# A change to a kernel

A Trainium2 kernel in raw Bass. Each change is traced through the code before it is run; then its result is given, and at the end why.

## The inputs

From the reference program:

~~~python
D_MODEL = 1024
BATCH = 1
SEQ = 256
DEPTH = 2
N_MIXERS = 4
EPS = 1e-6
MACARON_W = 0.5
D_FF = 2816
ROPE_BASE = 10000.0
REL_BUCKETS = 32
REL_MAX_DIST = 128
MLA_HEADS = 16
MLA_Q_RANK = 384
MLA_KV_RANK = 256
MLA_NOPE = 64
MLA_ROPE = 32
MLA_V = 64
MLA_Q_BLOCK = 128
RWKV_HEAD = 64
RWKV_HEADS = D_MODEL // RWKV_HEAD
RWKV_DECAY_LORA = 64
RWKV_A_LORA = 64
RWKV_GATE_LORA = 160
RWKV_GN_EPS = 64e-5
MOBA_HEADS = 16
MOBA_HEAD_DIM = D_MODEL // MOBA_HEADS
MOBA_BLOCK = 256
MOBA_TOPK = 3
MOBA_Q_CHUNK = 32
RET_HEADS = 4
RET_DK = D_MODEL // RET_HEADS
RET_DV = 2 * D_MODEL // RET_HEADS
RET_CHUNK = 128
RET_GN_EPS = 1e-5
DEPTH_2 = 1
CTX_LEN = 256
GRID_W = 64
MIX_WIDTH = D_MODEL
HY_WIDTH = MIX_WIDTH // 2
HG_WIDTH = MIX_WIDTH - HY_WIDTH
HG_HEADS = 4
HG_HEAD_DIM = HG_WIDTH // HG_HEADS
HY_ORDER = 2
HY_SHORT = 3
HY_BANDS = 16
HY_POS_DIM = 2 * HY_BANDS + 1
HY_FILTER_HIDDEN = 64
HY_DECAY_TARGET = 1e-2
HY_FAST_DECAY = 0.3
HY_SLOW_DECAY = 1.5
HY_WINDOW_SHIFT = 0.05
def setup_inputs(seed=0):
    out = dict(first_inputs(seed))
    for name, value in second_inputs(seed + 1).items():
        if name != "x":
            out[name + "_2"] = value
    return out
def setup_inputs(seed=0):
    import zlib
    import numpy as np
    out = dict(_drawn_inputs(seed))
    spreads = {}
    factors = {'mla_q_norm': 4.717,
     'rwkv_wd1': 4.492,
     'rwkv_wd2': 4.583,
     'rwkv_a0': 3.289,
     'rwkv_gn_b': 6.034,
     'ctx_2': 8.0,
     'c_ctx_2': 8.0,
     'norm1_g_2': 2.968,
     'hy_conv_b_2': 6.742,
     'hy_pos_b1_2': 3.593,
     'hy_freq1_2': 8.0,
     'hy_freq2_2': 8.0,
     'hy_norm_g_2': 4.83,
     'hg_lb_2': 6.098,
     'hg_norm_g_2': 6.924,
     'norm2_g_2': 5.123}
    for name, (base, spread) in spreads.items():
        noise = np.random.default_rng([zlib.crc32(name.encode()), seed]).standard_normal(out[name].shape)
        drawn = base * np.exp(spread * noise) if base else spread * noise
        out[name] = jnp.asarray(drawn.astype(out[name].dtype))
    for name, factor in factors.items():
        out[name] = (out[name] * factor).astype(out[name].dtype)
    return out
~~~

## The kernel

This version passes the check below. Parts that the changes do not touch are left out, as marked.

~~~python
from contextlib import ExitStack
import numpy as np
import concourse.bass as bass
from concourse import mybir
P = 128
D = 1024
KT = D // P
T = 256
TT = T // P
FF = 2816
FG = 256
NG = FF // FG
# ... lines 13 to 16 left out
EPS = 1e-6
HEADS = 16
NOPE, ROPE = 64, 32
QK = NOPE + ROPE
HD = 64
# ... lines 22 to 33 left out
SEQ_MOE = 52
PER_EXPERT = 24
ADA_FIRST = 2
N_MODS = 72 + 72 + 48
# ... lines 38 to 43 left out
def layout(sizes):
    at, out = 0, {}
# ... lines 46 to 121 left out
    first, last = np.log(1e-2) / 1.5, np.log(1e-2) / 0.3
    deltas = np.abs(np.linspace(first, last, HYW, dtype=np.float32))
    window = np.exp(-pos[:, None].astype(np.float64) * deltas[None, :]) + 0.05
    both = np.stack([window, window], 1)
# ... lines 126 to 148 left out
def lay_out(i):
# ... lines 150 to 174 left out
    out["c_rows"] = np.broadcast_to(np.concatenate([np.asarray(i[k]).reshape(1, D) for k in ("c", "c_2", "c_ctx_2")], 1),
                                    (P, 3 * D))
    ada = np.concatenate([np.asarray(i["ada_w"])[0].T, np.asarray(i["ada_w"])[1].T, np.asarray(i["ada_w_2"])[0].T])
    out["ada"] = ada.reshape(-1, 2, P, D).transpose(0, 2, 1, 3).reshape(-1, P, 2 * D)
# ... lines 179 to 181 left out
    out["ffn_down"] = np.asarray(i["ffn_w_out"]).reshape(NFFN * NG, 2, P, D).transpose(0, 2, 1, 3).reshape(NFFN * NG, P, SLOT)
# ... lines 183 to 188 left out
    ukv = np.concatenate([ukv[:, :, :NOPE].reshape(256, D), ukv[:, :, NOPE:].reshape(256, D)], 1)
# ... lines 190 to 192 left out
    low[0, :, :D] = k_major(dw)
    low[0, :64, D:] = np.asarray(i["rwkv_wd2"])[0]
    low[1, :, :KT * 160] = k_major(np.asarray(i["rwkv_wg1"])[0])
    low[2, :64, :D] = np.asarray(i["rwkv_wa2"])[0]
    low[2, :, D:] = np.asarray(i["rwkv_wg2"])[0][:P]
    low[3, :32, :D] = np.asarray(i["rwkv_wg2"])[0][P:]
# ... lines 199 to 204 left out
    out["w2"] = np.asarray(i["exp_w2_2"])[0].reshape(NE * 8, 2, P, D)
# ... lines 206 to 212 left out
def build(nc, a, out):
    with ExitStack() as ctx:
# ... lines 215 to 217 left out
        def sem(name):
            if name not in sems:
                sems[name] = ctx.enter_context(nc.semaphore(name))
            return sems[name]
# ... lines 222 to 227 left out
        mods = sb("mods", N_MODS)
        cmods = sb("cmods", 16)
        dots = sb("dots", 16)
        coef = sb("coef", 64)
        rstd = sb("rstd", T)
# ... lines 233 to 239 left out
        ADA0 = FFN0 - NADA * SLOT - 3 * D
        gate_w, up_w, down_w = (arena[:, FFN0 + i * SLOT:FFN0 + (i + 1) * SLOT] for i in range(3))
        c_rows = arena[:, FFN0 - 3 * D:FFN0]
        ps = ctx.enter_context(nc.psum_tensor("ps", [P, 8, 512], F32))
        def v(name, i=0, n=1):
            o, _ = VEC[name]
            return vec[:, o + i:o + i + n]
        def k(name, i=0, n=None):
            o, m = CON[name]
            return con[:, o + i:o + i + (m if n is None else n)]
# ... lines 250 to 254 left out
        x3, h3, sq3 = (tiles(t[:, :]) for t in (xT, hT, sq))
        gate3, up3 = tiles(gate_w[:, :], FG), tiles(up_w[:, :], FG)
        down3 = tiles(down_w[:, :], D)
        sil3, hid3 = tiles(sil[:, :]), tiles(hid[:, :])
        ident, ones, blk = k("ident"), k("ones"), k("blk")
# ... lines 260 to 262 left out
        def ada_slot(j):
            return tiles(ar(ADA0 + j * SLOT, SLOT), D)
        def acc(m):
            return ps[:, 2 + m // 2, (m % 2) * T:(m % 2 + 1) * T]
        def half(bank, m):
            return ps[:, bank + m // 2, (m % 2) * T:(m % 2 + 1) * T]
        def bc(ap, n):
            return ap.unsqueeze(2).to_broadcast([ap.shape[0], ap.shape[1], n])
        def bcm(ap, n):
            return ap.unsqueeze(1).to_broadcast([ap.shape[0], n, ap.shape[1]])
        m_c = tiles(ar(0, 6 * T))
        m_q = tiles(ar(1536, HEADS * T))
        m_k = tiles(ar(5632, HEADS * T))
        m_v = tiles(ar(9728, TT * D), D)
# ... lines 277 to 282 left out
        m_o = h3
# ... lines 284 to 335 left out
        ctx3 = tiles(ar(B1 + 6144, 2048))
        hc3 = tiles(ar(B1 + 17408, 2048))
        mix3 = h3
# ... lines 339 to 344 left out
        e_h = tiles(ar(0, TT * D), D)
# ... lines 346 to 363 left out
        o_row = tiles(ar(23024, TT * D), D)
# ... lines 365 to 391 left out
        def _(sp):
            for dst, name in ((con, "con"), (vec, "vec"), (xT, "xT")):
                sp.dma_start(dst[:, :], a[name]).then_inc(sem("start_landed"), 16)
            sp.dma_start(c_rows, a["c_rows"]).then_inc(sem("start_landed"), 16)
            def ada_round(r, wait):
                for j in range(NADA):
                    if wait:
                        sp.wait_ge(sem("ada_used"), 4 * r - 3 + j)
                    sp.dma_start(ada_slot(j).rearrange("p a b -> p (a b)"), a["ada"][4 * r + j, :, :]) \
                        .then_inc(sem(f"ada_landed{j}"), 16)
            def ffn(n):
                with sp.Fori(0, NG) as g:
                    t = g + NG * n
                    sp.wait_ge(sem("gate_used"), t + 1)
                    sp.dma_start(gate_w[:, :], a["ffn_gate"][t, :, :]).then_inc(sem("gate_landed"), 16)
                    sp.wait_ge(sem("gate_up_ready"), 2 * t + 1)
                    sp.dma_start(up_w[:, :], a["ffn_up"][t, :, :]).then_inc(sem("up_landed"), 16)
                    sp.wait_ge(sem("down_used"), t + 1)
                    sp.dma_start(down_w[:, :], a["ffn_down"][t, :, :]).then_inc(sem("down_landed"), 16)
                    if n < 2:
                        ada_round(t + ADA_FIRST, True)
            def load(seq):
                if seq >= NRING:
                    name, n = slot_done(seq - NRING)
                    sp.wait_ge(sem(name), n)
                sp.dma_start(slot(seq), a["ring_w"][seq, :, :]).then_inc(sem(f"ring_landed{seq % NRING}"), 16)
            def expert_load(e, j):
                dst = slot(SEQ_MOE + j)
                if j < 8:
                    d = sp.dma_start(dst, a["w1"][8 * e + j, :, :])
                elif j < 16:
                    d = sp.dma_start(dst, a["w3"][8 * e + (j - 8), :, :])
                else:
                    d = sp.dma_start(tiles(dst, D), a["w2"][8 * e + (j - 16), :, :, :].rearrange("t p n -> p t n"))
# ... lines 426 to 430 left out
                load(seq)
            ffn(1)
# ... lines 433 to 439 stand in the diff
            for seq in range(SEQ_B2, SEQ_B2 + NRING):
                load(seq)
            sp.wait_ge(sem("filter_done"), 2)
            sp.dma_start(ctx3.rearrange("p a b -> p (a b)"), a["ctxT"]).then_inc(sem("ctx_landed"), 16)
            for seq in range(SEQ_B2 + NRING, SEQ_MOE):
                load(seq)
# ... lines 446 to 452 stand in the diff
                    sp.wait_ge(sem("moe_slot"), PER_EXPERT * e + (j - NRING + 1))
                    expert_load(e, j)
                for j in range(NRING):
                    sp.wait_ge(sem("moe_slot"), PER_EXPERT * e + (PER_EXPERT - NRING + j + 1))
                    expert_load(e + 1, j)
            for j in range(NRING, PER_EXPERT):
                sp.wait_ge(sem("moe_slot"), PER_EXPERT * (NE - 1) + j - NRING + 1)
                expert_load(NE - 1, j)
            sp.wait_ge(sem("row_ready"), 1)
            sp.dma_start(out.rearrange("(t p) n -> p t n", p=P), o_row).then_inc(sem("out_stored"), 16)
            sp.wait_ge(sem("out_stored"), 16)
        @block.tensor
        def _(pe):
            mm, tr = nc.tensor.matmul, nc.tensor.transpose
# ... lines 467 to 476 stand in the diff
                    if b < len(signals):
# ... lines 478 to 493 stand in the diff
                            last.then_inc(sem("gate_used"), 1)
                        else:
                            pe.wait_ge(sem("up_landed"), 16 * t + 16)
                        for kt in range(KT):
                            last = mm(ps[:, ft, T:2 * T], up3[:, kt, ft * P:(ft + 1) * P], h3[:, kt, :],
# ... lines 499 to 501 left out
                    for ft in range(2):
                        pe.wait_ge(sem("hid_ready"), 2 * t + ft + 1)
                        for m in range(KT):
                            last = mm(acc(m), down3[:, ft, m * P:(m + 1) * P], hid3[:, ft, :],
                                      start=False, stop=True, skip_group_check=True)
                    last.then_inc(sem("down_used"), 1)
            def k_outer(out_of, seq0, rhs3, done):
                for kt in range(KT):
                    if kt % 2 == 0:
                        landed(seq0 + kt // 2)
                    for m in range(KT):
                        last = mm(out_of(m), slot(seq0 + kt // 2)[:, (kt % 2) * D + m * P:(kt % 2) * D + (m + 1) * P],
                                  rhs3[:, kt, :], start=(kt == 0 and m % 2 == 0), stop=kt == KT - 1,
                                  skip_group_check=True)
# ... lines 516 to 526 stand in the diff
                pe.wait_ge(sem("mla_c"), 4)
                for o, k0, k1 in ((0, 0, 3), (T, 3, 5)):
                    for kt in range(k0, k1):
                        last = mm(ps[:, 3, o:o + T], ones, sq3[:, kt, :], start=kt == k0, stop=kt == k1 - 1)
# ... lines 531 to 550 left out
                for i in range(4):
                    tt, hb = i // 2, i % 2
                    for kt in range(2):
                        last = mm(ps[:, 4 + i, :], m_c[:, 3 + kt, tt * P:(tt + 1) * P],
                                  slot(6 + kt)[:, D + hb * 512:D + (hb + 1) * 512], start=kt == 0, stop=kt == 1)
# ... lines 556 to 593 left out
                k_outer(acc, 8, m_o, "proj_slot")
# ... lines 595 to 600 left out
            def rwkv():
# ... lines 602 to 617 left out
                for m in range(KT):
                    last = mm(half(0, m), slot(12)[0:64, D + m * P:D + (m + 1) * P], hid3[0:64, 0, :], start=True, stop=True)
# ... lines 620 to 629 left out
                for m in range(KT):
                    mm(half(0, m), slot(14)[:, D + m * P:D + (m + 1) * P], sil3[:, 0, :], start=True, stop=False)
# ... lines 632 to 651 left out
                for p, (name, left, right) in enumerate(c_first):
                    for c in range(NCH):
                        cut = slice(c * CH, (c + 1) * CH)
                        if p >= 2:
                            n = {2: 0, 3: 1, 5: 2, 7: 3}.get(p)
                            if n is None:
# ... lines 658 to 660 left out
                        heads((4 * p + c) % 8, left[:, :, cut], k("i64") if right is None else right[:, :, cut]) \
# ... lines 662 to 702 left out
                            pe.wait_ge(sem("rw_y"), c - 2)
                        heads(5 + (c - 1) % 2, c_ab[c - 1], k("i64")).then_inc(sem("rw_out"), 1)
                pe.wait_ge(sem("rwkv_y"), 1)
# ... lines 706 to 712 stand in the diff
                mm(ps[0:64, 1, 0:T], f_pos[0:64, 64:128], f_in[0:64, 0, 0:T], start=True, stop=True) \
                    .then_inc(sem("filter_mm"), 1)
                pe.wait_ge(sem("filter_sin"), 2)
# ... lines 716 to 719 left out
                for o in range(2):
                    pe.wait_ge(sem("filter_abs"), o + 1)
                    for n in range(4):
                        last = mm(ps[:, o, :], ones, sq[:, n * HYW:(n + 1) * HYW], start=n == 0, stop=n == 3)
                    last.then_inc(sem("filter_l1"), 1)
                cos, sin, cosq = bigt("cos", T), bigt("sin", T), bigt("cosq", P)
                for o in range(2):
# ... lines 727 to 729 left out
                    for ft in range(2):
                        for tt in range(TT):
                            mm(ps[:, 2 + ft, :], cos[:, tt, ft * P:(ft + 1) * P], f_sum[:, tt, :], start=tt == 0, stop=tt == 1)
                        for tt in range(TT):
                            mm(ps[:, 4 + ft, :], sin[:, tt, ft * P:(ft + 1) * P], f_dif[:, tt, :], start=tt == 0, stop=tt == 1)
                    for tt in range(TT):
# ... lines 736 to 745 stand in the diff
                        pe.wait_ge(sem("b2_evac"), u - 6)
                    w = tiles(slot(SEQ_B2 + s), 256)
                    for j in range(2):
                        o = ps[:, u % 7, j * T:(j + 1) * T]
                        for kt in range(KT):
                            if what == "i":
                                last = mm(o, src[:, kt, j * P:(j + 1) * P], w[:, kt, :], start=kt == 0, stop=kt == KT - 1)
                            else:
                                last = mm(o, w[:, kt, j * P:(j + 1) * P], src[:, kt, :], start=kt == 0, stop=kt == KT - 1)
                    last.then_inc(sem("b2_unit"), 1)
            def hgrn():
# ... lines 757 to 808 left out
                for b in range(2):
                    last = mm(ps[:, 4 + b, :], ones, sq[:, b * 512:(b + 1) * 512], start=True, stop=True)
                last.then_inc(sem("hg_out"), 1)
            def hyena():
# ... lines 813 to 819 left out
                for o in range(2):
# ... lines 821 to 824 left out
                    for ft in range(2):
                        for b, table in ((0, cos), (2, sinq)):
                            for tt in range(TT):
                                u = y_t[:, tt, 0:HYW] if o == 0 else y_z[:, tt, :]
                                last = mm(ps[:, b + ft, :], table[:, tt, ft * P:(ft + 1) * P], u, start=tt == 0, stop=tt == 1)
# ... lines 830 to 841 left out
                    last.then_inc(sem("hy_back"), 1)
                pe.wait_ge(sem("hy_mixed"), 4)
# ... lines 844 to 852 stand in the diff
                    for kt in range(KT):
                        last = mm(ps[:, 4, tt * NE:(tt + 1) * NE], h3[:, kt, tt * P:(tt + 1) * P], v("rw", kt * NE, NE),
# ... lines 855 to 879 left out
            def experts():
                open_banks(4)
                with pe.Fori(0, NE) as e:
# ... lines 883 to 899 left out
                    for j in range(8):
                        w = weights(16 + j)
                        for t2 in range(2):
                            n, i = (2 * j + t2) // 4, (2 * j + t2) % 4
                            for nn in range(2):
                                q = 64 * nn + 32 * t2
                                last = mm(ps[q:q + 32, 3, :], e_hT[:, i, 32 * n:32 * n + 32],
                                          w[:, t2 * D + nn * 512:t2 * D + (nn + 1) * 512],
# ... lines 908 to 919 left out
            norm(0)
            ffn(0, 1)
            norm(1)
            mla()
            norm(2)
            ffn(1, 3)
            norm(3)
            ffn(2, 4)
            norm(4)
            rwkv()
            norm(5)
            ffn(3, 6)
            filters()
            norm(6)
            norm(7)
            norm(8)
            b2_in()
            hgrn()
            hyena()
            norm(9)
# ... lines 940 to 948 stand in the diff
        def _(act):
            f = nc.scalar.activation
            def copy(dst, src):
                return f(dst, src, ACT.Copy)
            def two(ap):
                return ap.rearrange("p b (h t) -> p (b h) t", t=T)
            n_root = [0]
            def root(buf):
# ... lines 957 to 970 stand in the diff
                    for ft in range(2):
                        act.wait_ge(sem("gate_up_ready"), 2 * t + ft + 2)
                        f(sil3[:, ft, :], ps[:, ft, 0:T], ACT.Silu).then_inc(sem("silu_ready"), 1)
            def mla():
# ... lines 975 to 979 left out
                f(sq3[:, 0:5, :], m_c[:, 0:5, :], ACT.Square).then_inc(sem("mla_c"), 1)
# ... lines 981 to 990 left out
                for b in range(4):
# ... lines 992 to 995 left out
                    for hh in range(4):
                        f(m_p0[:, hh, :], ps[:, s, hh * P:(hh + 1) * P], ACT.Exp, bias=st[:, 8 + hh:9 + hh],
                          scale=QK ** -0.5, accum_out=st[:, 16 + hh:17 + hh]).then_inc(sem("mla_exp"), 1)
                        f(m_p1[:, hh, :], half(s + 1, hh), ACT.Exp, bias=st[:, 12 + hh:13 + hh],
                          scale=QK ** -0.5, accum_out=st[:, 20 + hh:21 + hh]).then_inc(sem("mla_exp"), 1)
# ... lines 1001 to 1007 left out
            def rwkv():
# ... lines 1009 to 1016 left out
                for n, (dst, bias) in enumerate(((r_w, "w0"), (r_a, "a0"))):
                    act.wait_ge(sem("rwkv_low2"), n + 1)
                    for m in range(KT):
                        last = f(dst[:, m, :], half(0, m), ACT.Sigmoid, bias=v(bias, m))
# ... lines 1021 to 1028 left out
                for m in range(KT):
                    last = f(r_x[:, m, :], half(0, m), ACT.Copy, scale=v("k_k", m))
# ... lines 1031 to 1034 left out
                f(sq3, r_x, ACT.Square).then_inc(sem("rwkv_kk2"), 1)
                root(sq3)
# ... lines 1037 to 1039 left out
                f(r_e2, r_g, ACT.Exp, scale=-1.0).then_inc(sem("rwkv_E"), 1)
                act.wait_ge(sem("rwkv_Gp"), 1)
                f(r_e3, r_w, ACT.Exp).then_inc(sem("rwkv_E"), 1)
                for p, (name, left, right) in enumerate(c_first):
                    if right is None:
# ... lines 1045 to 1074 left out
            def b2_in():
                for u, (s, what, context) in enumerate(B2_UNITS):
                    act.wait_ge(sem("b2_unit"), u + 1)
                    src = ps[:, u % 7, :]
                    src2 = src.rearrange("p (h t) -> p h t", t=T)
# ... lines 1080 to 1092 left out
            def hgrn():
# ... lines 1094 to 1104 left out
                f(sq3[:, 0:4, :], g_F[:, 0], ACT.Square).then_inc(sem("hg_os"), 1)
                root(g_F[:, 1])
            def hyena():
                act.wait_ge(sem("hg_mixed"), 1)
                for m in range(12):
                    f(y_c[:, m, :], hy_p[:, m, :], ACT.Identity, scale=v("conv_w", 12 + m), bias=v("conv_b", m)) \
# ... lines 1111 to 1115 left out
                for tt in range(TT):
                    f(sq[:, tt * HYW:(tt + 1) * HYW], y_m[:, tt, :], ACT.Square, accum_out=small[:, 208 + tt:209 + tt]) \
                        .then_inc(sem("hy_square"), 1)
                root(small[:, 208:210])
                for m in range(4):
                    act.wait_ge(sem("hy_back"), m + 1)
                    f(mix3[:, m, :], ps[:, m, 0:T], ACT.Copy, scale=v("hy_norm_g", m)).then_inc(sem("hy_mixed"), 1)
# ... lines 1123 to 1135 left out
            def experts():
                with act.Fori(0, NE) as e:
                    act.wait_ge(sem("moe_slot"), PER_EXPERT * e + 8)
                    f(e_s, ps[:, 0, :], ACT.Silu).then_inc(sem("moe_silu"), 1)
                    act.wait_ge(sem("moe_turned"), e + 1)
                    copy(e_hT, ps[:, 2, :].rearrange("p (i c) -> p i c", c=P)).then_inc(sem("moe_hT"), 1)
                    act.wait_ge(sem("moe_slot"), PER_EXPERT * e + PER_EXPERT)
# ... lines 1143 to 1170 stand in the diff
            act.wait_ge(sem("row_turned"), 1)
            copy(o_row, ps[:, 0:4, :].rearrange("p (t b) c -> p t (b c)", t=TT)).then_inc(sem("row_ready"), 1)
# ... lines 1173 to 1179 stand in the diff
        @block.vector
        def _(dve):
            n_order = [0]
            def done(ins):
                n_order[0] += 1
                ins.then_inc(sem("dve_order"), 1)
                dve.wait_ge(sem("dve_order"), n_order[0])
            tt_, ts, stt, cp = (nc.vector.tensor_tensor, nc.vector.tensor_scalar, nc.vector.scalar_tensor_tensor,
# ... lines 1188 to 1191 left out
            n_root = [0]
            def inverse_root(ins, buf):
                n_root[0] += 1
# ... lines 1195 to 1219 stand in the diff
                                                   1.0, 0.0, ALU.mult, ALU.add, dots[:, col:col + 1]).then_inc(sem(done_sem), 1)
                dve.wait_ge(sem("ada_kept"), r)
                for j in range(NADA):
                    dve.wait_ge(sem(f"ada_landed{j}"), 16 * r + 16)
                    w = ada_slot(j)
                    if context:
                        dve.wait_ge(sem("ada_context"), 9 * (r - 18) + 2 * j)
                        for i in range(2):
                            dot(w[:, i, :], 2, 8 + 2 * j + i, i, ar(0, 2 * D), "ada_context")
# ... lines 1229 to 1234 left out
                cp(mods[:, bass.ds(8 * r, 8)], dots[:, 0:8]).then_inc(sem("ada_kept"), 1)
                if context:
                    dve.wait_ge(sem("ada_context"), 9 * (r - 18) + 8)
                    cp(cmods[:, bass.ds(8 * (r - 18), 8)], dots[:, 8:16]).then_inc(sem("ada_context"), 1)
            def hidden(t):
                for ft in range(2):
                    dve.wait_ge(sem("silu_ready"), 2 * t + ft + 1)
                    tt_(hid3[:, ft, :], sil3[:, ft, :], ps[:, ft, T:2 * T], ALU.mult).then_inc(sem("hid_ready"), 1)
            def ffn(n):
                for lo, hi, row, context in {0: [(0, NG, 0, False)], 1: [(0, 5, 0, False), (5, 7, 1, True), (7, NG, 1, False)]} \
# ... lines 1245 to 1250 left out
                    with dve.Fori(lo, hi) as g:
                        t = g + NG * n
                        hidden(t)
                        if row is not None:
# ... lines 1255 to 1257 left out
            def ada_bias(lo, hi, kept):
                dve.wait_ge(sem("ada_kept"), kept)
                done(tt_(mods[:, lo:hi], mods[:, lo:hi], v("ada_b", lo, hi - lo), ALU.add))
# ... lines 1261 to 1263 left out
            def mla():
                dve.wait_ge(sem("mla_in"), 7)
                r2 = m_rope
                done(ts(r2[:, 0, :], ps[:, 3, 0:T], 1.0 / 384, EPS, ALU.mult, ALU.add))
                inverse_root(ts(r2[:, 1, :], ps[:, 3, T:2 * T], 1.0 / 256, EPS, ALU.mult, ALU.add), r2)
                for m in range(5):
                    g = v("q_norm", m) if m < 3 else v("kv_norm", m - 3)
                    last = stt(out=m_c[:, m, :], in0=m_c[:, m, :], scalar=g, in1=r2[:, 0 if m < 3 else 1, :],
# ... lines 1272 to 1278 left out
                cp(m_k[64:96, 1:HEADS, :], bcm(m_k[64:96, 0, :], HEADS - 1)).then_inc(sem("mla_k_rope"), 1)
                for b in range(8):
                    dve.wait_ge(sem("mla_q"), b + 1)
                    q, src = m_q[:, 2 * b:2 * b + 2, :], ps[:, b, :].rearrange("p (h t) -> p h t", t=T)
                    done(tt_(q[64:96], src[64:96], bcm(rope[64:96, :], 2), ALU.mult))
                    done(tt_(m_rope[64:96], src[96:128], bcm(rope[96:128, :], 2), ALU.mult))
# ... lines 1285 to 1289 left out
                for b in range(4):
# ... lines 1291 to 1293 left out
                    done(tt_(s0, s0, bcm(k("causal"), 4), ALU.add))
                    done(tt_(s1[:, :, P:T], s1[:, :, P:T], bcm(k("causal"), 4), ALU.add))
                    done(red(st[:, 0:4], s0, AXX, ALU.max))
                    done(red(st[:, 4:8], s1, AXX, ALU.max))
                    ts(st[:, 8:16], st[:, 0:8], -(QK ** -0.5), None, ALU.mult).then_inc(sem("mla_max"), 1)
# ... lines 1299 to 1302 left out
                    dve.wait_ge(sem("mla_turned"), b + 1)
                    cp(m_t1, s0).then_inc(sem("mla_t1"), 1)
# ... lines 1305 to 1311 stand in the diff
                for n, part in enumerate((3, 4, 5, 0, 1, 2)):
                    dst = r_b if n % 2 else r_g
# ... lines 1314 to 1319 left out
                    for m in range(KT):
                        last = stt(out=dst[:, m, :], in0=r_x[:, m, :], scalar=v("mu", 8 * part + m), in1=h3[:, m, :],
# ... lines 1322 to 1324 left out
                done(ts(r_w, r_w, -float(np.exp(-0.5)), None, ALU.mult))
                dve.wait_ge(sem("rwkv_rkv"), 2)
                for m in range(KT):
                    last = ts(r_g[:, m, :], r_a[:, m, :], -1.0, v("k_a", m), ALU.add, ALU.mult)
                done(last)
                done(stt(out=r_k, in0=r_g, scalar=1.0, in1=r_k, op0=ALU.add, op1=ALU.mult))
                dve.wait_ge(sem("rwkv_rkv"), 3)
                for m in range(KT):
                    last = stt(out=r_b[:, m, :], in0=r_r[:, m, :], scalar=v("r_k", m), in1=r_k[:, m, :],
# ... lines 1334 to 1342 left out
                ts(sq3, two(ps[:, 0:4, :]), 1e-24, None, ALU.max).then_inc(sem("root_in"), 1)
                dve.wait_ge(sem("root_out"), n_root[0])
                nc.vector.reciprocal(sq3, sq3)
# ... lines 1346 to 1350 left out
                done(tt_(r_x, r_x, sq3, ALU.mult))
                done(tt_(r_a, r_a, r_x, ALU.mult))
                dve.wait_ge(sem("rwkv_E"), 3)
                stt(out=r_x, in0=r_x, scalar=-1.0, in1=r_e3, op0=ALU.mult, op1=ALU.mult)
# ... lines 1355 to 1359 left out
                for p, (name, left, right) in enumerate(c_first):
                    if right is not None:
                        for c in range(NCH):
                            src = heads((4 * p + c) % 8)
                            n += 1
                            dve.wait_ge(sem("rw_first"), 4 * p + c + 1)
                            if name == "m":
                                nc.vector.copy_predicated(c_t[c], bcm(low[:, 0:HD], KT), src).then_inc(sem("rw_first_d"), 1)
                                dve.wait_ge(sem("rw_first_d"), n)
                                nc.vector.copy_predicated(c_tt[c], bcm(up[:, 0:HD], KT), c_ab[c]).then_inc(sem("rw_T"), 1)
                            else:
                                dst = {"ab": c_ab, "ak": c_ak, "rb": c_rb, "rk": c_rk}[name][c]
                                tt_(dst, src, bcm(k("before" if name in ("ab", "ak") else "upto"), KT), ALU.mult) \
                                    .then_inc(sem("rw_first_d"), 1)
                for lev in range(1, 6):
                    for c in range(NCH):
                        dve.wait_ge(sem("rw_Z"), 4 * (lev - 1) + c + 1)
                        dve.wait_ge(sem("rw_T"), 4 * (lev - 1) + c + 1)
                        at = slice(lev * HD, (lev + 1) * HD)
                        if lev < 5:
                            nc.vector.copy_predicated(c_t[c], bcm(low[:, at], KT), heads(c))
                        nc.vector.copy_predicated(c_tt[c], bcm(up[:, at], KT), heads(4 + c)).then_inc(sem("rw_T"), 1)
                for c in range(NCH):
# ... lines 1383 to 1392 left out
                    done(ts(st[:, 0:8], st[:, 0:8], 1.0 / HD, None, ALU.mult))
# ... lines 1394 to 1396 left out
                    inverse_root(ts(st[:, 8:16], st[:, 8:16], 1.0 / HD, GN_EPS, ALU.mult, ALU.add), st[:, 8:16])
# ... lines 1398 to 1404 left out
            def filters():
# ... lines 1406 to 1419 left out
                for n, (b, fr) in enumerate((("pos_b1", "freq1"), ("pos_b2", "freq2"))):
# ... lines 1421 to 1426 left out
                    ts(arg, arg, 3.1415925, -3.1415925, ALU.min, ALU.max).then_inc(sem("filter_arg"), 1)
# ... lines 1428 to 1435 left out
                for o in range(2):
# ... lines 1437 to 1439 left out
                    rn, bias = f_rn[:, o, :], f_bias[:, o, :]
# ... lines 1441 to 1444 left out
                    tt_(f_B[o], ps[:, 4:6, :], bcm(rn, 2), ALU.mult).then_inc(sem("filter_done"), 1)
# ... lines 1446 to 1453 left out
            def hgrn():
# ... lines 1455 to 1467 left out
                ts(g_q, g_q, float(P) ** -0.5, None, ALU.mult).then_inc(sem("hg_gates"), 1)
# ... lines 1469 to 1472 left out
                for lev in range(NLEV + 2):
# ... lines 1474 to 1497 left out
                    if lev <= NLEV:
                        dve.wait_ge(sem("hg_level"), lev + 1)
                        for d in range(2):
                            for tt in range(TT):
                                src = ps[:, 4 * (lev % 2) + 2 * d + tt, :].rearrange("p (h s) -> p h s", s=P)
# ... lines 1503 to 1510 left out
                inverse_root(ts(r, two(ps[:, 4:6, :]), 1.0 / P, EPS, ALU.mult, ALU.add), r)
                done(stt(out=o, in0=o, scalar=v("hg_norm_g"), in1=r, op0=ALU.mult, op1=ALU.mult))
                tt_(mix3[:, 4:8, :], o, g_g, ALU.mult).then_inc(sem("hg_mixed"), 1)
            def hyena():
                rows = T // GRID
                for m in range(12):
# ... lines 1517 to 1519 left out
                    done(stt(out=y[:, :, 1:GRID], in0=p_[:, :, 0:GRID - 1], scalar=v("conv_w", m), in1=y[:, :, 1:GRID],
                             op0=ALU.mult, op1=ALU.add))
                    last = stt(out=y[:, :, 0:GRID - 1], in0=p_[:, :, 1:GRID], scalar=v("conv_w", 24 + m),
                               in1=y[:, :, 0:GRID - 1], op0=ALU.mult, op1=ALU.add)
                last.then_inc(sem("hy_conv"), 1)
                for o in range(2):
                    dve.wait_ge(sem("hy_u"), o + 1)
                    tmp = sq[:, 1024:1536]
                    for ft in range(2):
                        uc, us = ps[:, ft, :], ps[:, 2 + ft, :]
                        A, B, Dd = f_A[o][:, ft, :], f_B[o][:, ft, :], (f_D[o] if ft == 0 else f_A[o][:, 1, :])
                        done(tt_(y_cc[:, ft, :], uc, A, ALU.mult))
                        done(tt_(tmp, us, B, ALU.mult))
                        done(tt_(y_cc[:, ft, :], y_cc[:, ft, :], tmp, ALU.subtract))
                        done(tt_(y_ss[:, ft, :], uc, B, ALU.mult))
                        done(tt_(tmp, us, Dd, ALU.mult))
                        last = tt_(y_ss[:, ft, :], y_ss[:, ft, :], tmp, ALU.add)
# ... lines 1537 to 1542 left out
                inverse_root(ts(small[:, 208:210], small[:, 208:210], 1.0 / HYW, EPS, ALU.mult, ALU.add), small[:, 208:210])
                tt_(y_m, y_m, bc(small[:, 208:210], HYW), ALU.mult).then_inc(sem("hy_normed"), 1)
            def routing():
# ... lines 1546 to 1556 left out
                for tt in range(TT):
                    done(tt_(e_diag[:, tt * NE:(tt + 1) * NE, :], bcm(ident, NE), bc(e_aff[:, tt, :], P), ALU.mult))
                dve.wait_ge(sem("early_landed"), 16)
                before = n_order[0]
                for e in range(NE):
# ... lines 1562 to 1564 left out
                    for tt in range(TT):
                        cmp = e_cmp[:, 4 * (e % 2) + 2 * tt:4 * (e % 2) + 2 * tt + 2, :]
                        stt(out=cmp[:, 0, :], in0=half(0, e), scalar=e_aff[:, tt, e:e + 1], in1=unit, op0=ALU.is_gt,
                            op1=ALU.mult, accum_out=e_rank[:, tt, e:e + 1])
                        last = stt(out=cmp[:, 1, :], in0=half(0, e), scalar=e_aff[:, tt, e:e + 1], in1=e_early[:, tt, :],
# ... lines 1570 to 1574 left out
                for tt in range(TT):
                    done(tt_(e_sel[:, tt], bcm(k("iota"), NE), bc(e_rank[:, tt, :], CAP), ALU.is_equal))
# ... lines 1577 to 1582 left out
            def experts():
                def tokens(at):
                    cp(e_xe, e_x[:, :, at]).then_inc(sem("moe_x"), 1)
# ... lines 1586 to 1596 left out
                gated(NE - 1)
            def site(layer, s):
                return 72 * layer + 24 * s
# ... lines 1600 to 1606 stand in the diff
            ada_bias(0, 16, ADA_FIRST)
            modulated(0, 0, 0, 0.5)
            with dve.Fori(0, NG) as g:
# ... lines 1610 to 1615 left out
            modulated(1, 0, 1, 1.0)
# ... lines 1617 to 1619 left out
            modulated(2, 0, 2, 0.5)
# ... lines 1621 to 1624 left out
            done(tt_(cmods[:, :], cmods[:, :], v("ada_b", 144, 16), ALU.add))
            modulated(3, 1, 0, 0.5)
            gate_of(site(1, 0) + 16, 0.5)
            ffn(2)
            modulated(4, 1, 1, 1.0)
# ... lines 1630 to 1632 left out
            modulated(5, 1, 2, 0.5)
            gate_of(site(1, 2) + 16, 0.5)
            ffn(3)
# ... lines 1636 to 1656 stand in the diff
    import concourse.bacc as bacc
    from concourse.bass_utils import run_bass_kernel_spmd
    laid = lay_out(inputs)
# ... lines 1660 to 1664 left out
    out = nc.dram_tensor("out_0", (T, D), F32, kind="ExternalOutput").ap()
    build(nc, args, out)
    r = run_bass_kernel_spmd(nc, [arrays], core_ids=[0])
    return r.results[0]["out_0"].reshape(1, T, D)
~~~

## The check

Each version is built for the chip and then run in the instruction-level simulator with its race detector on. The run must end, and the outputs must be finite and agree with the reference within bounds. A version can fail by a data race, a semaphore race, a deadlock, NaN or inf, wrong values, a read of memory that it has not written, or a refusal by the build. The simulator fills memory that was never written with NaN and refuses most reads of bytes that still belong to an earlier tile. The race detector takes semaphore waits and drains, with what follows from them, as order. Queue order serves between TensorE's matmuls and transposes, except in the row-tile case below; on another engine it does not order a compute instruction's write after an earlier compute instruction's read, whatever the distance. It also counts as data races, when nothing orders them, two engines on one PSUM bank and 32-partition quadrant, reads included; two matmuls from different row tiles of one tiling mode into one bank and quadrant; and two Pool instructions in which different Q7 cores both read or both write the same 16 partitions, the cores being counted from each operand's start partition. A wait on an engine's compute instruction covers its earlier compute instructions. Most reads of SBUF or PSUM bytes last written under another tensor's name are refused, padding included.

## Change 1, to the kernel above

~~~diff
--- before.py
+++ after.py
@@ -433,7 +433,7 @@
             ffn(2)
             for seq in range(SEQ_RWKV, SEQ_B2):
                 load(seq)
-            sp.wait_ge(sem("x_ready"), 5)
+            sp.wait_ge(sem("x_ready"), 5 * KT)
             for dst, name in ((big, "big"), (f_win, "win"), (f_pos, "pos_w"), (f_bias.rearrange("p a b -> p (a b)"), "hy_bias")):
                 sp.dma_start(dst, a[name]).then_inc(sem("filter_landed"), 16)
             ffn(3)
@@ -446,7 +446,7 @@
             for j in range(NRING):
                 sp.wait_ge(sem("proj_slot"), 8 + j + 1)
                 expert_load(0, j)
-            sp.wait_ge(sem("x_ready"), 8)
+            sp.wait_ge(sem("x_ready"), 8 * KT)
             sp.dma_start(e_early.rearrange("p a b -> p (a b)"), a["earlier"]).then_inc(sem("early_landed"), 16)
             with sp.Fori(0, NE - 1) as e:
                 for j in range(NRING, PER_EXPERT):
@@ -467,10 +467,12 @@
             def landed(seq):
                 pe.wait_ge(sem(f"ring_landed{seq % NRING}"), 16 * (seq // NRING + 1))
             def norm(i):
-                pe.wait_ge(sem("squares"), i + 1)
                 for kt in range(KT):
+                    pe.wait_ge(sem("squares"), 4 * i + kt // 2 + 1)
                     last = mm(ps[:, 7, 0:T], ones, sq3[:, kt, :], start=kt == 0, stop=kt == KT - 1)
                 last.then_inc(sem("norm_sum"), 1)
+            def h_part(i, kt):
+                pe.wait_ge(sem("h_ready"), KT * (i - 1) + kt + 1)
             def open_banks(b0, signals=()):
                 for b in range(4):
                     mm_ = mm(ps[:, b0 + b, :], zeros[:, 0:P], zeros[:, :], start=True, stop=False, skip_group_check=True)
@@ -478,16 +480,16 @@
                         mm_.then_inc(sem(signals[b]), 1)
             def ffn(n, ready):
                 if n > 0:
-                    pe.wait_ge(sem("h_ready"), ready)
+                    h_part(ready, 0)
                     open_banks(2)
-                else:
-                    pe.wait_ge(sem("h_ready"), ready)
                 with pe.Fori(0, NG) as g:
                     t = g + NG * n
                     for ft in range(2):
                         if ft == 0:
                             pe.wait_ge(sem("gate_landed"), 16 * t + 16)
                         for kt in range(KT):
+                            if ft == 0:
+                                h_part(ready, kt)
                             last = mm(ps[:, ft, 0:T], gate3[:, kt, ft * P:(ft + 1) * P], h3[:, kt, :],
                                       start=kt == 0, stop=kt == KT - 1)
                         if ft == 1:
@@ -516,11 +518,12 @@
                     if kt % 2 == 1:
                         last.then_inc(sem(done), 1)
             def mla():
-                pe.wait_ge(sem("h_ready"), 2)
                 for s in range(3):
                     landed(s)
                 for m in range(6):
                     for kt in range(KT):
+                        if m == 0:
+                            h_part(2, kt)
                         last = mm(half(0, m), ring[:, kt * 768 + m * P:kt * 768 + (m + 1) * P], h3[:, kt, :],
                                   start=kt == 0, stop=kt == KT - 1)
                     last.then_inc(sem("mla_in"), 1)
@@ -706,7 +709,7 @@
                 k_outer(acc, 28, r_w, "proj_slot")
             def filters():
                 pe.wait_ge(sem("filter_landed"), 64)
-                pe.wait_ge(sem("x_ready"), 6)
+                pe.wait_ge(sem("x_ready"), 6 * KT)
                 zT = f_win[0:33, WIN["zT"][0]:WIN["zT"][0] + T]
                 mm(ps[0:64, 0, 0:T], f_pos[0:33, 0:64], zT, start=True, stop=True).then_inc(sem("filter_mm"), 1)
                 pe.wait_ge(sem("filter_sin"), 1)
@@ -736,10 +739,10 @@
                         last = mm(ps[:, 6, :], cosq[:, tt, :], f_sum[:, tt, :], start=tt == 0, stop=tt == 1)
                     last.then_inc(sem("filter_freq"), 1)
             def b2_in():
-                pe.wait_ge(sem("h_ready"), 7)
+                h_part(7, KT - 1)
                 for u, (s, what, context) in enumerate(B2_UNITS):
                     if context:
-                        pe.wait_ge(sem("h_ready"), 8)
+                        h_part(8, KT - 1)
                     src = hc3 if context else h3
                     landed(SEQ_B2 + s)
                     if u >= 7:
@@ -844,9 +847,9 @@
                 pe.wait_ge(sem("hg_mixed"), 1)
                 k_outer(acc, 48, mix3, "proj_slot")
             def routing():
-                pe.wait_ge(sem("h_ready"), 9)
                 for tt in range(TT):
                     for kt in range(KT):
+                        h_part(9, kt)
                         last = tr(ps[:, 2 * tt + kt // 4, (kt % 4) * P:(kt % 4 + 1) * P], h3[:, kt, tt * P:(tt + 1) * P], ident)
                 last.then_inc(sem("e_turned"), 1)
                 for tt in range(TT):
@@ -940,9 +943,9 @@
             routing()
             experts()
             norm(10)
-            pe.wait_ge(sem("h_ready"), 10)
             for tt in range(TT):
                 for kt in range(KT):
+                    h_part(10, kt)
                     last = tr(ps[:, 2 * tt + kt // 4, (kt % 4) * P:(kt % 4 + 1) * P], h3[:, kt, tt * P:(tt + 1) * P], ident)
             last.then_inc(sem("row_turned"), 1)
         @block.scalar
@@ -957,14 +960,23 @@
                 n_root[0] += 1
                 act.wait_ge(sem("root_in"), n_root[0])
                 f(buf, buf, ACT.Sqrt).then_inc(sem("root_out"), 1)
-            def squares(i, src):
+            n_shift = [0]
+            def norm(i, ready, src=x3, dst=h3, shift=None):
                 if i >= 1:
                     act.wait_ge(sem("norm_sum"), i)
-                f(sq3, src, ACT.Square).then_inc(sem("squares"), 1)
+                for b in range(4):
+                    if ready is not None:
+                        act.wait_ge(sem("x_ready"), KT * (ready - 1) + 2 * b + 2)
+                    f(sq3[:, 2 * b:2 * b + 2, :], src[:, 2 * b:2 * b + 2, :], ACT.Square).then_inc(sem("squares"), 1)
                 root(rstd[:, :])
-            def norm(i, ready):
-                act.wait_ge(sem("x_ready"), ready)
-                squares(i, x3)
+                if shift is not None:
+                    for m in range(KT):
+                        act.wait_ge(sem("h_scaled"), KT * n_shift[0] + m + 1)
+                        f(dst[:, m, :], dst[:, m, :], ACT.Identity, bias=shift[:, m:m + 1]).then_inc(sem("h_ready"), 1)
+                    n_shift[0] += 1
+            def modulated(i, ready, layer, s):
+                at = 72 * layer + 24 * s
+                norm(i, ready, shift=mods[:, at:at + 8])
             def ffn(n):
                 with act.Fori(0, NG) as g:
                     t = g + NG * n
@@ -1143,28 +1155,28 @@
                     copy(e_y, ps[:, 3, :]).then_inc(sem("moe_y"), 1)
             act.wait_ge(sem("start_landed"), 64)
             f(c_rows, c_rows, ACT.Silu).then_inc(sem("c_ready"), 1)
-            squares(0, x3)
+            modulated(0, None, 0, 0)
             ffn(0)
-            norm(1, 1)
+            modulated(1, 1, 0, 1)
             mla()
-            norm(2, 2)
+            modulated(2, 2, 0, 2)
             ffn(1)
-            norm(3, 3)
+            modulated(3, 3, 1, 0)
             ffn(2)
-            norm(4, 4)
+            modulated(4, 4, 1, 1)
             rwkv()
-            norm(5, 5)
+            modulated(5, 5, 1, 2)
             ffn(3)
             filters()
             act.wait_ge(sem("filter_done"), 2)
             norm(6, 6)
-            norm(7, 7)
+            norm(7, 7, shift=mods[:, 144:152])
             act.wait_ge(sem("ctx_landed"), 16)
-            squares(8, ctx3)
+            norm(8, None, ctx3, hc3, shift=cmods[:, 0:8])
             b2_in()
             hgrn()
             hyena()
-            norm(9, 8)
+            norm(9, 8, shift=mods[:, 144 + 24:144 + 32])
             routing()
             experts()
             norm(10, 9)
@@ -1173,7 +1185,7 @@
         @block.gpsimd
         def _(pool):
             nc.gpsimd.memset(zeros[:, :], 0.0).then_inc(sem("zeros"), 1)
-            pool.wait_ge(sem("h_ready"), 5)
+            pool.wait_ge(sem("h_ready"), 5 * KT)
             for c in range(NCH):
                 for buf in (c_t[c], c_tt[c]):
                     nc.gpsimd.tensor_copy(buf, bcm(k("i64"), KT)).then_inc(sem("rw_ident"), 1)
@@ -1195,25 +1207,20 @@
                 ins.then_inc(sem("root_in"), 1)
                 dve.wait_ge(sem("root_out"), n_root[0])
                 done(nc.vector.reciprocal(buf, buf))
-            def norm(i, src, dst, scale, shift=None, name="h_ready"):
+            def norm(i, src, dst, scale, name="h_scaled"):
                 dve.wait_ge(sem("norm_sum"), i + 1)
                 inverse_root(ts(rstd[:, :], ps[:, 7, 0:T], 1.0 / D, EPS, ALU.mult, ALU.add), rstd[:, :])
-                done(tt_(dst, src, bcm(rstd[:, :], KT), ALU.mult))
                 for m in range(KT):
-                    if shift is None:
-                        last = ts(dst[:, m, :], dst[:, m, :], scale[:, m:m + 1], None, ALU.mult)
-                    else:
-                        last = ts(dst[:, m, :], dst[:, m, :], scale[:, m:m + 1], shift[:, m:m + 1], ALU.mult, ALU.add)
-                last.then_inc(sem(name), 1)
+                    stt(out=dst[:, m, :], in0=src[:, m, :], scalar=scale[:, m:m + 1], in1=rstd[:, :], op0=ALU.mult, op1=ALU.mult) \
+                        .then_inc(sem(name), 1)
             def scale_of(at, g, src=mods, to=0):
                 done(stt(out=coef[:, to:to + 8], in0=src[:, at:at + 8], scalar=1.0, in1=g, op0=ALU.add, op1=ALU.mult))
             def gate_of(at, factor):
                 done(ts(coef[:, 8:16], mods[:, at:at + 8], factor, None, ALU.mult))
             def residual(src=None):
                 for m in range(KT):
-                    last = stt(out=x3[:, m, :], in0=acc(m) if src is None else src(m), scalar=coef[:, 8 + m:9 + m],
-                               in1=x3[:, m, :], op0=ALU.mult, op1=ALU.add)
-                last.then_inc(sem("x_ready"), 1)
+                    stt(out=x3[:, m, :], in0=acc(m) if src is None else src(m), scalar=coef[:, 8 + m:9 + m],
+                        in1=x3[:, m, :], op0=ALU.mult, op1=ALU.add).then_inc(sem("x_ready"), 1)
             def ada_round(r, row, context=False, junk=sq):
                 def dot(w, which, col, out_at, buf, done_sem):
                     nc.vector.tensor_tensor_reduce(buf[:, out_at * D:(out_at + 1) * D], w, c_rows[:, which * D:(which + 1) * D],
@@ -1305,7 +1312,7 @@
             def heads(bank):
                 return tiles(ps[:, bank, :], HD)
             def rwkv():
-                dve.wait_ge(sem("h_ready"), 5)
+                dve.wait_ge(sem("h_ready"), 5 * KT)
                 nc.vector.memset(sil3[:, 1, :], 0.0).then_inc(sem("zeros"), 1)
                 done(tt_(r_x[:, :, 1:T], h3[:, :, 0:T - 1], h3[:, :, 1:T], ALU.subtract))
                 done(ts(r_x[:, :, 0:1], h3[:, :, 0:1], -1.0, None, ALU.mult))
@@ -1600,7 +1607,7 @@
             def modulated(i, layer, s, factor):
                 at = site(layer, s)
                 scale_of(at + 8, v("norm_g", 8 * (3 * layer + s), 8))
-                norm(i, x3, h3, coef[:, 0:8], mods[:, at:at + 8])
+                norm(i, x3, h3, coef[:, 0:8])
             dve.wait_ge(sem("c_ready"), 1)
             for r in range(ADA_FIRST):
                 ada_round(r, 0, junk=hT)
@@ -1636,21 +1643,21 @@
             filters()
             norm(6, x3, x3, v("final_g", 0, 8), name="x_ready")
             scale_of(144 + 8, v("norm1_g", 0, 8))
-            norm(7, x3, h3, coef[:, 0:8], mods[:, 144:152])
+            norm(7, x3, h3, coef[:, 0:8])
             scale_of(8, v("norm1_g", 0, 8), src=cmods, to=16)
-            norm(8, ctx3, hc3, coef[:, 16:24], cmods[:, 0:8])
+            norm(8, ctx3, hc3, coef[:, 16:24])
             hgrn()
             hyena()
             gate_of(144 + 16, 1.0)
             mixed(2)
             scale_of(144 + 32, v("norm2_g", 0, 8))
-            norm(9, x3, h3, coef[:, 0:8], mods[:, 144 + 24:144 + 32])
+            norm(9, x3, h3, coef[:, 0:8])
             routing()
             experts()
             gate_of(144 + 40, 1.0)
             dve.wait_ge(sem("moe_o"), NE)
             residual(lambda m: half(4, m))
-            norm(10, x3, h3, v("final_g2", 0, 8))
+            norm(10, x3, h3, v("final_g2", 0, 8), name="h_ready")
 INPUTS = ("con", "big", "win", "earlier", "vec", "xT", "ctxT", "c_rows", "ada", "ffn_gate", "ffn_up", "ffn_down",
           "ring_w", "w1", "w3", "w2", "pos_w", "hy_bias")
 def kernel(**inputs):
~~~

### Trace

1. Hunks in order.
- SP: `x_ready` waits 5→40 and 8→64.
- PE `norm`: `squares` wait per kt; new `h_part` on `h_ready`.
- PE `ffn`, `mla`, `routing`, final transposes: `h_part` per kt; `filters` waits `x_ready` 48; `b2_in` uses `h_part(7,7)`, `h_part(8,7)`.
- ACT `norm`: four Squares per norm into `sq3`, each behind `x_ready`; new in-place Identity with `bias=shift` behind new semaphore `h_scaled`, increments `h_ready`; reads `mods`, `cmods`.
- Pool and DVE `rwkv`: `h_ready` 5→40.
- DVE `norm`: one `stt` per m, increments `h_scaled` (or `name`); `residual` increments `x_ready` per m, reading `acc(m)` or `half(4, m)`.
- DVE calls drop the shift; norm 10 takes `name="h_ready"`.

2. Counts. `x_ready` events: ffn0, mla, ffn1, ffn2, rwkv, ffn3, norm 6, `mixed(2)`, experts, giving 8, 16, …, 72. ACT's last wait for `ready=9` is 8·8+8=72. SP's 40 and 64 and PE's 48 close events 5, 8 and 6. Norms with a shift: 0–5, 7, 8, 9, nine in all, so `h_scaled` ends at 72, and ACT's last wait is 8·8+7+1=72. `h_ready` reaches 72 from ACT, then 80 from DVE norm 10; `h_part(10,7)`=80, `h_part(7,7)`=56 (norm 7), `h_part(8,7)`=64 (norm 8). `squares`: norm i gives 4i+1..4i+4; PE at kt=7 waits 4i+4. Every wait can be met. The residual call sites in the middle (lines 1610–1632) are left out.

3. Two incrementers on `h_ready`? DVE's increments 73–80 follow `norm_sum` 11, which follows ACT Squares of norm 10. A wait on that ACT instruction covers the earlier Identity increments, so DVE's increments come after all 72.

4. The removed `done(tt_(dst, src, ...))` carried a `dve_order` wait. The new `stt` reads `rstd` behind `done(nc.vector.reciprocal(buf, buf))`, and `coef` behind `done` in `scale_of`. Its read of `x3`, written by DVE's residual, is ordered through `x_ready` → Squares → `squares` → `norm_sum`. Next norm's write of `rstd` follows this norm's reads through `h_scaled` → ACT → later Squares → `norm_sum`; after norm 6 through `x_ready` 56. That chain is complete.

5. ACT's new reads of `mods` and `cmods`. `ada_bias` ends in `done(...)` on DVE before `modulated`, and `done(tt_(cmods...))` stands before norm 3; the `h_scaled` wait carries both. Later DVE writes to `mods[:, bass.ds(8*r, 8)]` start at r=2, columns 16 up, away from shift columns 0:8. Bias as a [128,1] fp32 SBUF operand is legal for ACTIVATE. Does `scale_of(144 + 8, ...)` overwrite `coef` under a read? Norm 6 reads `final_g`; `scale_of(..., to=16)` writes 16:24 while norm 7 reads 0:8. Disjoint.

6. Norm 7→8: ACT waits `norm_sum` 8 before rewriting `sq3`; Identity on `hc3[:, m]` waits `h_scaled` 56+m+1. DVE `ffn`'s `ada_round` junk `sq` runs after `hidden(t)`, which follows PE's norm matmuls through `h_ready`. `sq3` is covered on both sides.

7. Does PE now start on PSUM while DVE's residual is still reading it? Before, `x_ready` rose once, after the last `stt`. Now ACT's Square b=0 waits `KT*(ready-1)+2` only, that is residual m=0,1. PE `norm` at kt=0 waits `squares` 4i+1 and then writes `ps[:, 7, 0:T]`, all 128 partitions. At that point residual m=2..7 are not ordered before it. For `acc(m)`, the banks are 2+m//2 = 2..5; bank 7 is apart, so norms 1–6 and 9 are clean on this count. Norm 7 follows norm 6, which reads no PSUM in its `stt`.

8. The last residual differs: `residual(lambda m: half(4, m))`. `half(4, m)` is bank 4+m//2: m=0,1 bank 4; m=2,3 bank 5; m=4,5 bank 6; m=6,7 bank 7, with m=6 at `ps[:, 7, 0:T]` and m=7 at `ps[:, 7, T:2T]`. PE order: `experts()`, `norm(10)`. In norm 10:
- kt=0: `squares` ≥ 41, from ACT b=0, which waited `x_ready` ≥ 66 (m=0,1). Matmul with `start=True` writes `ps[:, 7, 0:T]`.
- kt=2: `squares` ≥ 42, `x_ready` ≥ 68 (m≤3).
- kt=4: ≥ 43, `x_ready` ≥ 70 (m≤5).
- kt=6: ≥ 44, `x_ready` ≥ 72, the first wait covering m=6,7.
Six matmuls write bank 7 with no order against DVE's reads for m=6 and m=7. For m=6 the bytes are the same.

9. Is there another line closing it? DVE's residual starts after `dve.wait_ge(sem("moe_o"), NE)`, so anything PE waits for inside `experts()` cannot follow the m=6 `stt`, since that `stt` itself follows the end of the expert output. Between `experts()` and the kt=0 matmul the only printed wait is on `squares`. ACT's other waits before Square b=0 are `norm_sum` ≥ 10 and those in its `experts`, all earlier than the residual. In the opposite direction DVE has no wait on PE between `moe_o` and `norm_sum` 11. The old code was ordered: `x_ready` 9 after m=7, then a single Square, then PE. The Trainium skill, "PSUM — Partial Sum Buffer", states that a TensorE write and a VectorE read of one bank and quadrant collide whether or not the columns overlap. The pair is unordered by the semaphores on every schedule: a data race, and if PE arrives first, m=6 reads sums of squares in place of expert output.

10. Remaining places. PE `ffn`: `open_banks(2)` behind `h_part(ready,0)`, which follows `norm_sum`, hence all four Squares and the whole residual; banks 2–5 are free. `mla` banks 0–2 and `routing`/final transposes into banks 0–3 start behind one `h_ready` increment, with the same chain; DVE's `stt` meanwhile touches SBUF only, and its read of bank 7 ended before `root_in`. In `ffn`, the first loop of `mla`, `routing` and the final transposes each `h3[:, kt]` read has its own `h_part`, and later ft, m or tt inherit them on PE. PE `filters` waits 48, covering the ffn3 residual. Norm 6 writes `x3` in place after `norm_sum` 7 covers ACT's reads. DVE's own reads of `h3` now depend on ACT's Identity: `rwkv` waits 40; the reads in DVE `routing`, if any, are in lines left out. `mixed` is left out as well. One more semaphore has to fit the 256 on the core, of which some are reserved.

11. Weighing. No deadlock appears in the counts and no illegal operand is printed. The fault established from printed lines is norm 10's kt=0 matmul into bank 7 against the experts residual's reads of `half(4, 6)` and `half(4, 7)`, unordered on every schedule. Wrong values would only follow from it; the race detector should report it first. The forecast is a data race near the end of the run.

Verdict before the run: it fails with a data race (chance of passing: 4 in 100).

### Result

The version failed with a data race.

~~~text
PsumBankConflict: PSUM bank conflict (core 0): PE WRITE(ps) and the earlier DVE READ(ps) both use PSUM bank 7, partitions 0-31, and nothing orders them: the earlier instruction is DVE instruction #1348 and engine PE is only synchronized with DVE instructions through #1343.
Prior Instruction I-7385 : DVE TensorScalarPtr out=[dt.float32@xT_set+1536:[[2048, 128], [1, 256]]] in=[dt.float32@ps_set+3584:[[4096, 128], [1, 256]], dt.float32@coef_set+14:[[64, 128], [1, 1]], dt.float32@xT_set+1536:[[2048, 128], [1, 256]]] op0=AluOpType.mult reverse0=False op1=AluOpType.add reverse1=False apply_transpose=False is_tensor_scalar_addr=False is_scalar_tensor_tensor=True is_tensor_tensor_scan=False negate_second_output=False  update:S[x_ready]++1
Current Instruction I-4909 :  PE Matmult wait:S[squares]>=41 out=[dt.float32@ps_set+3584:[[4096, 128], [1, 256]]] in=[dt.float32@sq_set:[[2048, 128], [1, 256]], dt.float32@con_set+128:[[3840, 128], [1, 128]]] start_tensor_calc=True stop_tensor_calc=False tile_size=(128, 128) tile_position=(0, 0) 
~~~

## Trying a fix

Steps 8 and 9 found this. `xT_set+1536` and `coef_set+14` give m=6; `ps_set+3584` is bank 7, column 0. `squares` >= 41 carries DVE only through #1343, m=1. PE needs `x_ready` 72, covering m=7 too, before `norm(10)`; the early Squares can stay.

~~~diff
--- before.py
+++ after.py
@@ -943,4 +943,5 @@
             routing()
             experts()
+            pe.wait_ge(sem("x_ready"), 9 * KT)
             norm(10)
             for tt in range(TT):
~~~

The count 72 is reached only by the m=7 `stt`, so both bank 7 reads precede the first matmul of `norm(10)`. DVE needs nothing from PE between `moe_o` and `norm_sum` 11, so no deadlock arises, and ACT keeps its four Squares. After it only the final transposes, the shared `h_ready` counts 73 to 80 and the numerical comparison remain untested; their printed orders hold, so a hidden second fault is a small risk. Chance of passing: 91 in 100.

The patched version passed the check.

The pass confirms that waiting for `x_ready` 72 clears the report and hides no second one; the patched version was not run on a chip. It cures the fault but gives up norm 10's overlap of PE matmuls with the residual. A full-count wait on ACT's first Square would also close it, delaying the Squares too. "only the final transposes" omits norm 10's remaining instructions, `copy(o_row, ...)` and the output store.

## Why change 1 failed

In the earlier kernel the residual's reads of bank 7 and the matmuls of `norm(10)` were ordered by the single `x_ready` increment after m=7, followed by one Square over all of `x3`, on which PE waited.

The rule comes from the check and from the Trainium skill, "PSUM — Partial Sum Buffer": accesses by two engines to one bank and quadrant need an order, from a semaphore wait, whose increment a drain may carry. That page says a collision raises an error and gives wrong reads, so a chip is exposed too.

The trace in hindsight. Steps 8 and 9 decided it and hold: the run reported the pair they derived, and one wait placed between `experts()` and `norm(10)` was enough to pass. Steps 2, 7 and 10 rested on left-out lines: the middle residual call sites, `mixed`, and DVE `routing`. The failing run reached norm 10 without an earlier report, and the patched version keeps those lines unchanged and passes, which settles those doubts for the simulator's check. Step 1 is false in one detail that did not bear on the result: the Squares of norms 0 and 8 have `ready=None` and are not each behind an `x_ready` wait.

To carry over. When one end-of-loop increment is split into per-piece increments, the consumer can start while the producer's later pieces still run. For every call site of the producer, including those that pass another source, list what its later pieces still read or write, in PSUM by bank and quadrant, against what the instructions that can now start early access.
